# A change to a kernel

A Trainium2 kernel in raw Bass. Each change is traced through the code before it is run; then its result is given, and at the end why.

## The inputs

From the reference program:

~~~python
D_MODEL = 1024
BATCH = 1
SEQ = 128
DEPTH = 2
DEC_BATCH = 1
DEC_SEQ = 128
PAST_LEN = 128
GRID_W = 64
HEAD_DIM = 64
N_MOD = 6
RMS_EPS = 1e-6
N_ATTN_LAYERS = (DEPTH + 1) // 2
N_REC_LAYERS = DEPTH // 2
A_HEADS = D_MODEL // (2 * HEAD_DIM)
A_KV_HEADS = A_HEADS // 4
WINDOW = 128
ROPE_BASE = 10000.0
QBLK = 128
B_HEADS = D_MODEL // (2 * HEAD_DIM)
NA_ROWS = 8
NA_COLS = 16
C_DIM = D_MODEL // 2
C_SHORT = 3
C_EMB = 33
C_FFN = 64
HYENA_MIN_DECAY = math.log(1e-2) / 1.5
HYENA_MAX_DECAY = math.log(1e-2) / 0.3
D_KDIM = 128
D_VDIM = 128
D_HEADS = (D_MODEL // 2) // D_VDIM
D_CHUNK = 32
N_EXPERTS = 64
TOP_K = 8
D_EXPERT = 256
D_SHARED = 256
ROUTE_SCALE = 2.5
MOE_BLK = 128
A_Q = A_HEADS * HEAD_DIM
A_KV = A_KV_HEADS * HEAD_DIM
B_W = B_HEADS * HEAD_DIM
ATTN_SPLITS = (A_Q, A_KV, A_KV, B_W, B_W, B_W)
ATTN_IN = A_Q + 2 * A_KV + 3 * B_W
D_KTOT = D_HEADS * D_KDIM
D_VTOT = D_HEADS * D_VDIM
REC_SPLITS = (3 * C_DIM, D_KTOT, D_KTOT, D_KTOT, D_VTOT, D_VTOT)
~~~

The reference program's inputs, by name, type and shape:

~~~text
x_prompt: float32 [1, 128, 1024]
x_sample: float32 [1, 128, 1024]
cache_a_k: float32 [1, 1, 128, 2, 64]
cache_a_v: float32 [1, 1, 128, 2, 64]
cache_b_k: float32 [1, 1, 128, 8, 64]
cache_b_v: float32 [1, 1, 128, 8, 64]
state_d_fwd: float32 [1, 1, 4, 128, 128]
state_d_bwd: float32 [1, 1, 4, 128, 128]
c: float32 [1, 1024]
c_ctx: float32 [1024]
w_ada: float32 [2, 1024, 6144]
b_ada: float32 [2, 6144]
norm_mix: float32 [2, 1024]
norm_ffn: float32 [2, 1024]
w_in_attn: float32 [1, 1024, 2304]
w_out_attn: float32 [1, 1024, 1024]
sink_a: float32 [1, 8]
rpb_b: float32 [1, 8, 15, 31]
w_in_rec: float32 [1, 1024, 4096]
w_out_rec: float32 [1, 1024, 1024]
conv_w: float32 [1, 3, 1536]
conv_b: float32 [1, 1536]
filt_w1: float32 [1, 33, 64]
filt_b1: float32 [1, 64]
filt_w2: float32 [1, 64, 64]
filt_b2: float32 [1, 64]
filt_w3: float32 [1, 64, 64]
filt_b3: float32 [1, 64]
filt_freq: float32 [1, 64]
filt_w4: float32 [1, 64, 1024]
d_skip: float32 [1, 512]
lb_fwd: float32 [2, 512]
lb_bwd: float32 [2, 512]
norm_d: float32 [1, 128]
w_router: float32 [2, 1024, 64]
router_bias: float32 [2, 64]
w_gate: float32 [2, 64, 1024, 256]
w_up: float32 [2, 64, 1024, 256]
w_down: float32 [2, 64, 256, 1024]
ws_gate: float32 [2, 1024, 256]
ws_up: float32 [2, 1024, 256]
ws_down: float32 [2, 256, 1024]
final_norm: float32 [1024]
~~~

## The kernel

This version passes the check below. Parts that the changes do not touch are left out, as marked.

~~~python
from contextlib import ExitStack
import math
import numpy as np
import concourse.bass as bass
from concourse import mybir
F32 = mybir.dt.float32
BF16 = mybir.dt.bfloat16
I32 = mybir.dt.int32
U8 = mybir.dt.uint8
U32 = mybir.dt.uint32
ALU = mybir.AluOpType
ACT = mybir.ActivationFunctionType
AX = mybir.AxisListType.X
P = 128
D = 1024
KC = D // P
G = 2
# ... lines 18 to 20 left out
NE, FE = 64, 256
# ... lines 22 to 25 left out
GRID_W, NA_COLS = 64, 16
NHD = 4
LEVELS = [64, 32, 16, 8, 4, 2, 1]
MAGIC = 1.5 * 2.0 ** 23
TWO_PI = 2.0 * math.pi
# ... lines 31 to 41 stand in the diff
    out["ident"] = np.eye(P)
    def exponents(back):
        u, x = t[:, None], t[None, :]
        if back:
# ... lines 46 to 51 left out
        return np.concatenate(blocks, axis=1)
    out["expo"] = np.concatenate([exponents(False), exponents(True)], axis=1)
    out["tail"] = np.concatenate([t[:, None] > t[None, :], t[:, None] < t[None, :]], axis=1)
# ... lines 55 to 74 left out
    pos = np.stack([t // GRID_W, t % GRID_W], axis=1)
# ... lines 76 to 78 left out
    cs = np.clip(col - NA_COLS // 2, 0, GRID_W - NA_COLS)
# ... lines 80 to 85 left out
    place, at = {}, 0
# ... lines 87 to 90 left out
    return (place, np.concatenate(list(out.values()), axis=1).astype(np.float32),
            np.concatenate(masks, axis=1).astype(np.float32))
def trunk_kernel(nc, A, out, place):
# ... lines 94 to 112 left out
    J, n_jobs = {}, 0
    for name, n in stages:
        J[name] = n_jobs
        n_jobs += n
    UNITS = [(0, True, hk, 0, 4) for hk in range(2)] + [(0, False, r, 0, 4) for r in range(2)]
# ... lines 118 to 127 left out
    with ctx:
        def sb(name, shape, dt=F32):
            return ctx.enter_context(nc.sbuf_tensor(name, shape, dt))
        def sem(name):
            return ctx.enter_context(nc.semaphore(name))
# ... lines 133 to 137 left out
        hT = sb("hT", [P, KC, G * P])
        gates = sb("gates", [P, G, 2, D])
        big = sb("big", [P, 32768])
# ... lines 141 to 143 left out
        cvec = sb("cvec", [P, G, KC])
        csg = sb("csg", [P, G, KC])
        cT = sb("cT", [P, KC, GROW + 1])
        mod = sb("mod", [P, 4, KC, G])
        gain = sb("gain", [P, 4, KC])
        wr = sb("wr", [P, KC, NE])
        rbias = sb("rbias", [P, 2, NE])
        gate = sb("gate", [P, G, NE])
        rt = sb("rt", [P, G, 2, NE])
        sel = sb("sel", [P, G, NE])
        rank = sb("rank", [P, G, NE])
        csum = sb("csum", [P, G, NE])
# ... lines 156 to 163 stand in the diff
        sink = sb("sink", [P, 8])
        att_st = sb("att_st", [P, NU, 6, 4])
        fsm = sb("fsm", [64, 4])
        nd = sb("nd", [P, P])
        rows_dram = [nc.dram_tensor(f"rows{l}", [NROW, D], F32, kind="Internal").ap() for l in range(2)]
        banks = [ctx.enter_context(nc.psum_tensor(f"bank{i}", [P, 512], F32)) for i in range(8)]
        def cs(name, a=0, n=None):
            lo, hi = place[name]
            return cst[:, lo + a:(lo + a + n if n is not None else hi)]
        ident = cs("ident")
# ... lines 174 to 201 left out
        QK = hT[:, :, :].rearrange("p (b a h) t -> p b a (h t)", b=2, a=2)
        gu_slot = [big[:, k * 4096:(k + 1) * 4096].rearrange("p (a c f) -> p a c f", a=2, c=KC) for k in range(U)]
        d_slot = [big[:, 16384 + k * 2048:16384 + (k + 1) * 2048].rearrange("p (c n) -> p c n", c=2) for k in range(U)]
        acc = wk[:, 10240:12288].rearrange("p (g n) -> p g n", g=G)
        xb = wk[:, 4096:7168].bitcast(BF16).rearrange("p (g a c t) -> p g a c t", g=G, a=3, c=KC)
        hg = wk[:, 7168:7168 + 2 * KC * CAP].rearrange("p (b c t) -> p b c t", b=2, c=KC)
        sgs = wk[:, 9216:9216 + 4 * CAP].rearrange("p (b n) -> p b n", b=2)
        hs = wk[:, 9728:9728 + 4 * CAP].rearrange("p (b n) -> p b n", b=2)
        split = xn
        ys = xn
# ... lines 212 to 219 left out
        ev_done = sem("ev_done")
# ... lines 221 to 234 left out
        gu_in = [sem(f"gu_in{k}") for k in range(U)]
        d_in = [sem(f"d_in{k}") for k in range(U)]
# ... lines 237 to 239 left out
        mod_ready, gate_ready = sem("mod_ready"), sem("gate_ready")
        ssq_ready, ms_ready, rt_ready = sem("ssq_ready"), sem("ms_ready"), sem("rt_ready")
        xn_ready, x_ready = sem("xn_ready"), sem("x_ready")
        rot_ready, nab_ready = sem("rot_ready"), sem("nab_ready")
# ... lines 244 to 250 stand in the diff
        rows_out = [sem(f"rows_out{b}") for b in range(2)]
        scattered = sem("scattered")
        rows_in = [sem(f"rows_in{b}") for b in range(4)]
        flag_ready, over_done, over_free, sh_step = sem("flag_ready"), sem("over_done"), sem("over_free"), sem("sh_step")
        OV = [{k: sem(f"over{l}_{k}") for k in ("in", "gu", "sg", "step", "h", "y", "ya", "yb", "idx", "out")} for l in range(2)]
# ... lines 256 to 279 left out
        def slot(n):
# ... lines 281 to 284 left out
        def after(eng, s, n):
            if not isinstance(n, int) or n > 0:
                eng.wait_ge(s, n)
        def fill(pe, j):
            if j >= 8:
                pe.wait_ge(ev_done, j - 7)
            return banks[j % 8]
        def take(eng, j):
            eng.wait_ge(mm_done, j + 1)
            if j:
                eng.wait_ge(ev_done, j)
            return banks[j % 8]
        def drained(eng, j):
            eng.wait_ge(ev_done, j + 1)
        block = ctx.enter_context(nc.Block())
        @block.sync
        def _(sp):
            sp.dma_start(cvec[:, 0, :], A["c_ctx"].rearrange("(p c) -> p c", c=KC)).then_inc(cvec_in, 16)
            sp.dma_start(cvec[:, 1, :], A["c"].rearrange("a (p c) -> (a p) c", c=KC)).then_inc(cvec_in, 16)
            def load_tiles(a, b, early=()):
                for n in range(a, b):
                    if n >= 3 and n - 3 not in early:
                        sp.wait_ge(mm_done, tile_job[n - 3] + 1)
                    sp.dma_start(slot(n), order[n]).then_inc(wt_in[n % 3], 16)
                    if n == 0:
                        sp.dma_start(x[:, 0, :], A["x_prompt"][0]).then_inc(x_in, 16)
                        sp.dma_start(x[:, 1, :], A["x_sample"][0]).then_inc(x_in, 16)
                    if n == 1:
                        sp.dma_start(cst[:, :], A["cst"]).then_inc(cst_in, 16)
            def load_gate_up(k, wg, wu, s=None):
                for i, w in enumerate((wg, wu)):
                    sp.dma_start(gu_slot[k][:, i], w.rearrange("(p c) f -> p c f", c=KC)).then_inc(s or gu_in[k], 16)
            def load_down(k, wd, s=None):
                sp.dma_start(d_slot[k], wd.rearrange("(p c) n -> p c n", c=2)).then_inc(s or d_in[k], 16)
            def of(w, l, e):
                return A[w][l, bass.ds(e, 1)].rearrange("a k n -> (a k) n") if not isinstance(e, int) else A[w][l, e]
            for l in range(2):
                load_tiles(tiles["ada", l] + 3 * l, tiles["out", l] + 2)
                sp.wait_ge(mm_done, tile_job[tiles["out", l] + 1] + 1)
                sp.wait_ge(x_ready, 2 * l + 1)
# ... lines 325 to 331 stand in the diff
                    after(sp, gu_filled, at - U + 1)
# ... lines 333 to 352 stand in the diff
                        load_down(0, of("w_down", l, e), ov["in"])
                if l == 0:
                    load_tiles(tiles["ada", 1], tiles["ada", 1] + 1, early=range(tiles["ada", 1]))
                sp.wait_ge(over_done, l + 1)
                for n in range(G * NR):
                    g, q = n // NR, n % NR
                    src = rows_dram[l].rearrange("(t r) d -> t r d", r=NR)[g * P:(g + 1) * P, q, :]
                    sp.dma_start(rows[n], src).then_inc(rows_in[n // 4], 16)
                if l == 0:
                    load_tiles(tiles["ada", 1] + 1, tiles["ada", 1] + 3, early=range(tiles["ada", 1]))
                    sp.wait_ge(x_ready, 2)
        @block.gpsimd
        def _(pool):
            def row(src, n):
                return src.unsqueeze(0).to_broadcast([P, n])
            def after_ada(l):
                for g in range(G):
                    for i, v in enumerate((2, 5)):
                        if l and g == 0 and i == 0:
                            pool.wait_ge(x_ready, 2)
                        drained(pool, J["ada", 11, l])
                        pool.partition_broadcast(gates[:, g, i, :], adarow[GROW * g:GROW * g + 1, v * D:(v + 1) * D],
# ... lines 375 to 393 stand in the diff
                    with pool.Fori(0, NE) as e:
                        pool.wait_ge(ov["ya"], 2 * e + 2)
                        pool.wait_ge(ov["yb"], 2 * e + 2)
# ... lines 397 to 403 stand in the diff
            pool.memset(cT[:, :, :], 0.0).then_inc(c_ready, 1)
            pool.dma_start(adarow, A["b_ada"][0].unsqueeze(0).to_broadcast([GROW + 1, N_MOD * D])).then_inc(bada_in, 16)
            pool.dma_start(fw1, A["filt_w1"][0]).then_inc(filt_in, 16)
            pool.dma_start(fw2, A["filt_w2"][0]).then_inc(filt_in, 16)
            pool.dma_start(fw3, A["filt_w3"][0]).then_inc(filt_in, 16)
            for i, w in enumerate(("filt_b1", "filt_b2", "filt_b3", "filt_freq")):
                pool.dma_start(fsm[:, i:i + 1], A[w][0].unsqueeze(1), allow_slow_non_contiguous=True).then_inc(filt_in, 16)
# ... lines 411 to 429 left out
            drained(pool, J["proj0"] + 9)
# ... lines 431 to 433 left out
            pool.dma_start(adarow, A["b_ada"][1].unsqueeze(0).to_broadcast([GROW + 1, N_MOD * D])).then_inc(bada_in, 16)
# ... lines 435 to 443 left out
            for g in range(G):
                for b in range(3):
                    if n == 0:
                        drained(pool, J["proj1"] + 5)
                    pool.wait_ge(shf_zero, n + 1)
                    s, c0 = n % 2, b * 512
                    for d, lo, k in ((0, 0, 112), (0, 112, 15), (1, 0, 112), (1, 112, 15)):
                        to, of = (lo + 1, lo) if d == 0 else (lo, lo + 1)
# ... lines 452 to 475 left out
        def _(pe):
# ... lines 477 to 499 left out
            def ada(l):
# ... lines 501 to 504 left out
                for kind, i in ADA[l]:
# ... lines 506 to 528 left out
                    else:
                        pe.wait_ge(hf_ready, 4)
                        m, of = ((0, 0), (2, 1), (3, 0))[i]
# ... lines 532 to 538 left out
            def attention():
# ... lines 540 to 558 left out
                for kind, u in ATT:
                    g, is_a, half, b0, n = UNITS[u]
# ... lines 561 to 672 left out
            def positions(l):
# ... lines 674 to 680 left out
                pe.matmul(bk[:, 2 * NE:3 * NE], ones, sel[:, 1, :], start=False, stop=True).then_inc(mm_done, 1)
            def dense_gate_up(gu, done, b0=2):
                for i in range(2):
                    for f in range(2):
                        for c in range(KC):
                            w = gu[:, i, c, :].rearrange("p (j f) -> p f j", f=2)[:, f, :]
                            mm = pe.matmul(banks[b0 + i][:, f * 256:(f + 1) * 256], w, hT[:, c, :], start=(c == 0), stop=(c == KC - 1))
                mm.then_inc(done, 1)
            def dense_down(wd, done, each):
                for i in range(4):
                    g, half = i // 2, i % 2
                    for f in range(2):
                        mm = pe.matmul(banks[4 + i][:, :], hbd[:, f * 256 + g * P:f * 256 + (g + 1) * P],
                                       wd[:, f, half * 512:(half + 1) * 512], start=(f == 0), stop=(f == 1))
                    if each or i == 3:
                        mm.then_inc(done, 1)
            def shared_gate_up(l):
                drained(pe, J[f"route{l}"] + 1)
                pe.wait_ge(gu_in[0], 32 * l * (NE // U + 1) + 32)
                dense_gate_up(gu_slot[0], sh_gu, SHB[l])
            def shared_down(l):
                pe.wait_ge(sh_h, l + 1)
                pe.wait_ge(d_in[0], 16 * l * (NE // U + 1) + 16)
                pe.wait_ge(ev_done, J[f"pos{l}"] + 1)
# ... lines 705 to 788 stand in the diff
                        pe.wait_ge(ov["in"], 48 * e + 48)
                        pe.wait_ge(ov["h"], e)
                        dense_gate_up(gu_slot[0], ov["gu"])
# ... lines 792 to 794 left out
                        dense_down(d_slot[0], ov["y"], True)
            for l in range(2):
# ... lines 797 to 801 left out
                if l == 0:
                    attention()
                    ready = lambda g: drained(pe, AJ["v", NU - 1])
# ... lines 805 to 819 left out
        def _(act):
            steps = [0]
            def link(ins):
                steps[0] += 1
                ins.then_inc(act_step, 1)
                act.wait_ge(act_step, steps[0])
# ... lines 826 to 859 left out
            def softmaxes():
                for u in range(NU):
                    g, is_a, half, b0, n = UNITS[u]
# ... lines 863 to 874 left out
            def gla_gates():
# ... lines 876 to 879 left out
                for g in range(G):
# ... lines 881 to 883 left out
                    act.activation(pr[:, CF:CF + 1024], pr[:, CF:CF + 1024], ACT.Sigmoid).then_inc(sg3_ready, 1)
                    act.activation(lbt[:, 0:512] if g == 0 else ob4, pr[:, CQ:CQ + 512], ACT.Sigmoid).then_inc(sg3_ready, 1)
                    act.activation(pr[:, 1024:1536], pr[:, CG:CG + 512], ACT.Sigmoid).then_inc(sg3_ready, 1)
# ... lines 887 to 891 left out
            def gla(g):
# ... lines 893 to 895 left out
                for r in range(2):
                    for h in range(NHD):
                        for i in range(2):
                            bk = take(act, J[f"glaE{g}"] + (r * NHD + h) * 2 + i)
                            act.activation(E[:, r, h, 4 * i:4 * i + 4, :].rearrange("p l t -> p (l t)"), bk[:, :],
                                           ACT.Exp).then_inc(ev_done, 1)
                if g == 0:
                    for r in range(2):
                        bk = take(act, J["tailE"] + r)
                        act.activation(QK[:, 1, r, :], bk[:, :], ACT.Exp).then_inc(ev_done, 1)
# ... lines 906 to 909 left out
            def route(l):
                for g in range(G):
# ... lines 912 to 914 left out
                    act.activation(rt[:, g, 0, :], bk[:, 0:NE], ACT.Sigmoid).then_inc(ev_done, 1)
            def tokens(l):
                for n in range(4):
                    act.wait_ge(mm_done, J[f"tok{l}"] + n + 1)
                    bk = banks[(J[f"tok{l}"] + n) % 8]
                    act.activation(xb[:, n // 2, 0, 4 * (n % 2):4 * (n % 2) + 4, :].rearrange("p c t -> p (c t)"), bk[:, :],
                                   ACT.Copy).then_inc(split_ready, 1)
            def dense_sigmoid(s, b0=2):
                act.activation(sgd, banks[b0][:, :], ACT.Sigmoid).then_inc(s, 1)
            def experts(l):
                act.wait_ge(sh_gu, l + 1)
                dense_sigmoid(sh_sg, SHB[l])
                act.wait_ge(sh_y, l + 1)
                for half in range(2):
# ... lines 929 to 966 stand in the diff
                with act.If(act.value_load(flagi[0:1, 0:1], min_val=0, max_val=1) > 0):
                    with act.Fori(0, NE) as e:
                        act.wait_ge(ov["gu"], e + 1)
                        dense_sigmoid(ov["sg"])
                        for i in range(2):
# ... lines 972 to 974 left out
                            act.activation(ys[:, 0, i * 512:(i + 1) * 512], banks[4 + i][:, :], ACT.Copy).then_inc(ov["ya"], 1)
            act.wait_ge(cvec_in, 32)
            act.activation(csg[:, :, :], cvec[:, :, :], ACT.Sigmoid).then_inc(c_sig, 1)
            for l in range(2):
# ... lines 979 to 987 left out
                if l == 0:
                    for i in range(10):
                        n = 512 if i < 8 else 256
                        if i < G:
                            bk = take(act, J["proj0"] + i)
                            act.activation(proj[:, i, 0:512].rearrange("p (h k d) -> p k h d", k=2, d=HD),
                                           bk[:, :].rearrange("p (k h d) -> p k h d", k=2, d=HD), ACT.Copy).then_inc(ev_done, 1)
# ... lines 995 to 1015 left out
        def _(dve):
            steps = [0]
            def link(ins):
                steps[0] += 1
                ins.then_inc(dve_step, 1)
                dve.wait_ge(dve_step, steps[0])
# ... lines 1022 to 1102 left out
            def attention():
# ... lines 1104 to 1108 left out
                def scores(u):
                    g, is_a, half, b0, n = UNITS[u]
# ... lines 1111 to 1113 left out
                    if g == 1 and not is_a:
                        hs = nab.rearrange("p (b r) k -> p b r k", r=2)[:, b0:b0 + n, half, :]
# ... lines 1116 to 1123 left out
                def denominators(u):
                    g, is_a, half, b0, n = UNITS[u]
# ... lines 1126 to 1130 left out
                def values(u):
                    g, is_a, half, b0, n = UNITS[u]
# ... lines 1133 to 1135 left out
                    dve.tensor_tensor(dst, bk[:, 0:n * HD].rearrange("p (b d) -> p b d", d=HD),
                                      att_st[:, u, 5, 0:n].unsqueeze(2).to_broadcast([P, n, HD]), ALU.mult).then_inc(ev_done, 1)
                for kind, u in ATT:
                    if kind == "s":
                        scores(u)
                    elif kind == "t":
# ... lines 1142 to 1144 left out
                        dve.tensor_copy(pTbuf[:, u % 2, :], bk[:, :]).then_inc(ev_done, 1)
# ... lines 1146 to 1148 left out
            def add_out(l):
                dve.wait_ge(gate_ready, 4 * l + 4)
                for i in range(4):
# ... lines 1152 to 1154 left out
                    dve.tensor_tensor(tmp, bk[:, :], gates[:, g, 0, c], ALU.mult).then_inc(ev_done, 1)
                    drained(dve, J[f"out{l}"] + i)
                    link(dve.tensor_tensor(x[:, g, c], x[:, g, c], tmp, ALU.add))
                dve.sem_inc(x_ready, 1)
            def top8(l):
                for g in range(G):
                    drained(dve, J[f"route{l}"] + g)
# ... lines 1162 to 1166 left out
                    ins = dve.tensor_tensor(sl, sl, bi, ALU.not_equal)
                    if g == 1:
                        ins.then_inc(mask_ready, 1)
                        dve.wait_ge(mask_ready, l + 1)
                    else:
                        link(ins)
                    link(dve.tensor_tensor(gate[:, g, :], sl, sc, ALU.mult))
                    link(dve.tensor_reduce(st[:, 6:7], gate[:, g, :], AX, ALU.add))
                    link(dve.reciprocal(st[:, 7:8], st[:, 6:7]))
                    link(dve.tensor_scalar(gate[:, g, :], gate[:, g, :], st[:, 7:8], 2.5, ALU.mult, ALU.mult))
            def ranks():
                src = sel[:, :, :]
                for n, d in enumerate((1, 2, 4, 8, 16, 32)):
                    dst = (rank, csum)[n % 2][:, :, :]
                    link(dve.tensor_copy(dst[:, :, 0:d], src[:, :, 0:d]))
# ... lines 1182 to 1189 stand in the diff
                    link(dve.tensor_reduce(gate8[:, q, :], csum[:, :, :], AX, ALU.add))
            def positions(l):
# ... lines 1192 to 1200 stand in the diff
                    g, cc = n // 2, slice(4 * (n % 2), 4 * (n % 2) + 4)
                    part = [xb[:, g, a, cc, :].rearrange("p c t -> p (c t)") for a in range(3)]
                    rem = split[:, g, (n % 2) * 512:(n % 2) * 512 + 512]
                    dve.wait_ge(split_ready, 4 * l + n + 1)
                    bk = take(dve, J[f"tok{l}"] + n)
                    dve.tensor_tensor(rem, bk[:, :], part[0], ALU.subtract).then_inc(ev_done, 1)
                    drained(dve, J[f"tok{l}"] + n)
                    link(dve.tensor_copy(part[1], rem))
                    link(dve.tensor_tensor(rem, rem, part[1], ALU.subtract))
                    dve.tensor_copy(part[2], rem).then_inc(tok_ready, 1)
                dve.wait_ge(tok_ready, 4 * l + 4)
            def dense_hidden(sg, n_sg, step, n_step, done, b0=2):
                dve.wait_ge(sg, n_sg)
                dve.tensor_tensor(sgd, sgd, banks[b0][:, :], ALU.mult).then_inc(step, 1)
                dve.wait_ge(step, n_step)
                dve.tensor_tensor(hbd, sgd, banks[b0 + 1][:, :], ALU.mult).then_inc(done, 1)
            def shared_out(l):
                dve.wait_ge(sh_y, l + 1)
                for half in range(2):
                    ins = dve.tensor_copy(acc[:, 1, half * 512:(half + 1) * 512], banks[6 + half][:, :])
# ... lines 1221 to 1273 stand in the diff
                        dve.wait_ge(rows_in[(g * NR + q) // 4], 64 * (l + 1))
                        link(dve.scalar_tensor_tensor(out=acc[:, g, :], in0=rows[g * NR + q], scalar=gate8[:, q, g:g + 1],
                                                      in1=acc[:, g, :], op0=ALU.mult, op1=ALU.add))
                    link(dve.tensor_tensor(acc[:, g, :], acc[:, g, :], gates[:, g, 1, :], ALU.mult))
                    link(dve.tensor_tensor(x[:, g, :], x[:, g, :], acc[:, g, :], ALU.add))
# ... lines 1279 to 1288 stand in the diff
                    dve.tensor_scalar(over, pos[:, :, :], float(CAP) - 0.5, None, ALU.is_gt).then_inc(ov["step"], 1)
                    dve.wait_ge(ov["step"], 1)
                    dve.tensor_tensor(pos[:, :, :], rank[:, :, :], cs("tok").unsqueeze(2).to_broadcast([P, G, NE]),
                                      ALU.add).then_inc(ov["step"], 1)
                    dve.wait_ge(ov["step"], 2)
                    dve.tensor_tensor(pos[:, :, :], pos[:, :, :], over, ALU.mult).then_inc(ov["step"], 1)
                    dve.wait_ge(ov["step"], 3)
                    with dve.Fori(0, NE) as e:
# ... lines 1297 to 1303 stand in the diff
                            dve.tensor_copy(ys[:, 1, i * 512:(i + 1) * 512], banks[6 + i][:, :]).then_inc(ov["yb"], 1)
            def hyena():
                n = 0
                for g in range(G):
                    for b in range(3):
# ... lines 1309 to 1316 left out
                        for d, tap in ((0, 0), (1, 2)):
                            link(dve.tensor_tensor(shf[:, s, d, :], shf[:, s, d, :], convw[:, tap, c], ALU.mult))
                            link(dve.tensor_tensor(u, u, shf[:, s, d, :], ALU.add))
                        link(dve.tensor_tensor(u, u, convw[:, 3, c], ALU.add))
# ... lines 1321 to 1328 left out
                    dve.tensor_tensor(yi, zr[:, :], sB, ALU.mult).then_inc(ev_done, 1)
# ... lines 1330 to 1332 left out
                    dve.tensor_tensor(t, zi[:, :], sD, ALU.mult).then_inc(ev_done, 1)
                    drained(dve, j + 1)
                    dve.tensor_tensor(yi, yi, t, ALU.add).then_inc(y_spec_ready, 1)
                    y = take(dve, j + 2)
                    dve.tensor_tensor(xn[:, g, 0:512], y[:, :], proj[:, g, 0:512], ALU.mult).then_inc(ev_done, 1)
                    drained(dve, j + 2)
                dve.sem_inc(hy_done, 1)
            def gla_gates():
                dve.wait_ge(gla_in, 64)
                dve.tensor_tensor(lbt, lb1, lb0, ALU.subtract).then_inc(lbd_ready, 1)
# ... lines 1343 to 1354 left out
            def gla(g):
# ... lines 1356 to 1359 left out
                def build(lev):
# ... lines 1361 to 1368 left out
                    for dst, src, e, k in ((Q, 0, Ef, 1), (Q, 0, Eb, 0), (K, 1, Ef, 0), (K, 2, Eb, 1)):
                        ins = dve.tensor_tensor(par(dst, k), par(glaT[:, src], k), par(e, k), ALU.mult)
# ... lines 1371 to 1388 left out
                if g == 1:
                    dve.wait_ge(mm_done, J["glaS1"] + 8)
                    for r in range(2):
                        ins = dve.tensor_tensor(QK[:, 0, r, :].rearrange("p (h t) -> p h t", h=NHD), glaT[:, 0],
# ... lines 1393 to 1471 left out
~~~

## The check

Each version is built for the chip and then run in the instruction-level simulator with its race detector on. The run must end, and the outputs must be finite and agree with the reference within bounds. A version can fail by a data race, a semaphore race, a deadlock, NaN or inf, wrong values, a read of memory that it has not written, or a refusal by the build. The simulator fills memory that was never written with NaN and refuses most reads of bytes that still belong to an earlier tile. The race detector takes semaphore waits and drains, with what follows from them, as order. Queue order serves between TensorE's matmuls and transposes, except in the row-tile case below; on another engine it does not order a compute instruction's write after an earlier compute instruction's read, whatever the distance. It also counts as data races, when nothing orders them, two engines on one PSUM bank and 32-partition quadrant, reads included; two matmuls from different row tiles of one tiling mode into one bank and quadrant; and two Pool instructions in which different Q7 cores both read or both write the same 16 partitions, the cores being counted from each operand's start partition. A wait on an engine's compute instruction covers its earlier compute instructions. Most reads of SBUF or PSUM bytes last written under another tensor's name are refused, padding included.

## Change 1, to the kernel above

~~~diff
--- before.py
+++ after.py
@@ -31,11 +31,13 @@
 PI_1, PI_2 = 6.28125, 0.0019350051879882812
 PI_3 = TWO_PI - PI_1 - PI_2
 BIG = 1e30
-CAP = 48
+CAP = 128
 NR = 8
 NROW = G * P * NR
 SKIP = NROW
 U = 4
+NP = NE // 2
+V = U // 2
 def constants():
     t = np.arange(P)
     out = {}
@@ -156,8 +158,9 @@
         pos = sb("pos", [P, G, NE])
         rk = sb("rk", [P, G, NE, 2], BF16)
         gate8 = sb("gate8", [P, NR, G])
-        onehot = sb("onehot", [P, 2, G, CAP], BF16)
-        idx = sb("idx", [P, U + G], I32)
+        cnt = sb("cnt", [P, NE])
+        onehot = sb("onehot", [P, 2, 2, G, CAP], BF16)
+        idx = sb("idx", [P, 2 + G], I32)
         flag = sb("flag", [P, 2])
         flagi = sb("flagi", [P, 1], I32)
         st = sb("st", [P, 32])
@@ -244,7 +247,7 @@
         negm_ready, exp_ready, o_ready = sem("negm_ready"), sem("exp_ready"), sem("o_ready")
         split_ready, tok_ready, mask_ready = sem("split_ready"), sem("tok_ready"), sem("mask_ready")
         sh_gu, sh_sg, sh_h, sh_y, sh_out = (sem(f"sh_{k}") for k in ("gu", "sg", "h", "y", "out"))
-        oh_ready = sem("oh_ready")
+        oh_first, oh_ready = sem("oh_first"), sem("oh_ready")
         hg_filled, hga_ev, hgb_ev = sem("hg_filled"), sem("hga_ev"), sem("hgb_ev")
         gu_filled, sg_ready, hid_step, h_ready = sem("gu_filled"), sem("sg_ready"), sem("hid_step"), sem("h_ready")
         y_filled, ya_ev, yb_ev, idx_ready = sem("y_filled"), sem("ya_ev"), sem("yb_ev"), sem("idx_ready")
@@ -325,7 +328,7 @@
                 sp.wait_ge(kv_out, 64)
                 load_gate_up(0, A["ws_gate"][l], A["ws_up"][l])
                 load_down(0, A["ws_down"][l])
-                def load(e, k):
+                def load(e, p, k):
                     at = l * NE + e
                     if isinstance(e, int) and e == 0:
                         sp.wait_ge(sh_gu, l + 1)
@@ -333,20 +336,20 @@
                     load_gate_up(k, of("w_gate", l, e), of("w_up", l, e))
                     if isinstance(e, int) and e == 0:
                         sp.wait_ge(sh_y, l + 1)
-                    after(sp, y_filled, at - U + 1)
+                    after(sp, y_filled, l * NP + p - V + 1)
                     load_down(k, of("w_down", l, e))
                 for e in (1, 2, 3, 0):
-                    load(e, e)
+                    load(e, e // 2, e)
                 with sp.Fori(1, NE // U) as i:
                     for k in range(U):
-                        load(U * i + k, k)
+                        load(U * i + k, V * i + k // 2, k)
                 sp.wait_ge(flag_ready, l + 1)
                 if l == 0:
-                    sp.wait_ge(y_filled, (l + 1) * NE)
-                sp.wait_ge(ya_ev, (l + 1) * NE)
+                    sp.wait_ge(y_filled, (l + 1) * NP)
+                sp.wait_ge(ya_ev, (l + 1) * NP)
                 ov = OV[l]
                 with sp.If(sp.value_load(flagi[0:1, 0:1], min_val=0, max_val=1) > 0):
-                    sp.wait_ge(y_filled, (l + 1) * NE)
+                    sp.wait_ge(y_filled, (l + 1) * NP)
                     with sp.Fori(0, NE) as e:
                         sp.wait_ge(ov["y"], 4 * e)
                         load_gate_up(0, of("w_gate", l, e), of("w_up", l, e), ov["in"])
@@ -375,19 +378,19 @@
                                                  channels=P).then_inc(gate_ready, 1)
             bound = pool.to_reg(NROW - 1)
             def experts(l):
-                def scatter(e, b, k):
-                    at = l * NE + e
+                def scatter(p, b):
+                    at = l * NP + p
                     after(pool, ya_ev, at + 1)
                     after(pool, yb_ev, at + 1)
                     after(pool, idx_ready, at + 1)
                     pool.sem_inc(scattered, 1)
-                    pool.indirect_dma_start(rows_dram[l], bass.IndirectOffsetOnAxis(ap=idx[0:CAP, k:k + 1].bitcast(U32), axis=0),
+                    pool.indirect_dma_start(rows_dram[l], bass.IndirectOffsetOnAxis(ap=idx[0:CAP, b:b + 1].bitcast(U32), axis=0),
                                             ys[0:CAP, b, :], None, bounds_check=bound, oob_is_err=False).then_inc(rows_out[b], 16)
-                with pool.Fori(0, NE // U) as i:
-                    for k in range(U):
-                        scatter(U * i + k, k % 2, k)
+                with pool.Fori(0, NP // V) as i:
+                    for j in range(V):
+                        scatter(V * i + j, j)
                 for b in range(2):
-                    pool.wait_ge(rows_out[b], 16 * (l + 1) * NE // 2)
+                    pool.wait_ge(rows_out[b], 16 * (l + 1) * NP // 2)
                 pool.wait_ge(flag_ready, l + 1)
                 ov = OV[l]
                 with pool.If(pool.value_load(flagi[0:1, 0:1], min_val=0, max_val=1) > 0):
@@ -397,7 +400,7 @@
                         pool.wait_ge(ov["idx"], e + 1)
                         pool.sem_inc(scattered, 1)
                         for g in range(G):
-                            pool.indirect_dma_start(rows_dram[l], bass.IndirectOffsetOnAxis(ap=idx[:, U + g:U + g + 1].bitcast(U32), axis=0),
+                            pool.indirect_dma_start(rows_dram[l], bass.IndirectOffsetOnAxis(ap=idx[:, 2 + g:3 + g].bitcast(U32), axis=0),
                                                     ys[:, g, :], None, bounds_check=bound, oob_is_err=False).then_inc(ov["out"], 16)
                         pool.wait_ge(ov["out"], 32 * e + 32)
                 pool.sem_inc(over_done, 1)
@@ -705,84 +708,69 @@
                 dense_down(d_slot[0], sh_y, False)
             def experts(l):
                 extra = l + 1
-                def gather(e, b):
-                    at = l * NE + e
+                def gather(p, e, b):
+                    at = l * NP + p
                     after(pe, oh_ready, at + 1)
                     after(pe, hga_ev, at)
                     after(pe, hgb_ev, at)
+                    after(pe, idx_ready, at - 1)
                     for c in range(KC):
                         o = banks[c // 4][:, (c % 4) * CAP:(c % 4 + 1) * CAP]
                         for n in range(2 * 3):
-                            pe.matmul(o, xb[:, n // 3, n % 3, c, :], onehot[:, b, n // 3, :], start=(n == 0), stop=(n == 5))
-                    for g in range(G):
-                        mm = pe.matmul(banks[1][0:CAP, 4 * CAP:4 * CAP + 2], onehot[:, b, g, :],
-                                       rk[:, g, bass.ds(e, 1), :].rearrange("p a n -> p (a n)"), start=(g == 0), stop=(g == 1))
+                            pe.matmul(o, xb[:, n // 3, n % 3, c, :], onehot[:, b, 1, n // 3, :], start=(n == 0), stop=(n == 5))
+                    for n in range(4):
+                        g, second = n // 2, n % 2
+                        mm = pe.matmul(banks[6 + b][0:CAP, 0:2], onehot[:, b, second, g, :],
+                                       rk[:, g, bass.ds(e + second, 1), :].rearrange("p a n -> p (a n)"), start=(n == 0), stop=(n == 3))
                     mm.then_inc(hg_filled, 1)
-                def gate_up(e, b, k):
-                    at = l * NE + e
-                    after(pe, hga_ev, at + 1)
-                    after(pe, hgb_ev, at + 1)
-                    after(pe, h_ready, at - 1)
-                    arrived(gu_in[k], 32, e, k)
+                def gate_up(p, e, b, k, it):
+                    after(pe, hga_ev, l * NP + p + 1)
+                    after(pe, hgb_ev, l * NP + p + 1)
+                    after(pe, h_ready, l * NE + e - 1)
+                    arrived(gu_in[k], 32, it, k)
                     for i in range(2):
                         for f in range(2):
-                            o = banks[2 + b][:, (2 * i + f) * CAP:(2 * i + f + 1) * CAP]
+                            o = banks[2 + k % 2][:, (2 * i + f) * CAP:(2 * i + f + 1) * CAP]
                             for c in range(KC):
                                 w = gu_slot[k][:, i, c, :].rearrange("p (j f) -> p f j", f=2)[:, f, :]
                                 mm = pe.matmul(o, w, hg[:, b, c, :], start=(c == 0), stop=(c == KC - 1))
                     mm.then_inc(gu_filled, 1)
-                def down(e, b, k):
-                    at = l * NE + e
-                    after(pe, h_ready, at + 1)
-                    after(pe, ya_ev, at - 1)
-                    after(pe, yb_ev, at - 1)
-                    arrived(d_in[k], 16, e, k)
+                def down(p, j, it, back=0):
+                    at = l * NP + p
+                    after(pe, h_ready, 2 * at + 2)
+                    after(pe, ya_ev, at)
+                    after(pe, yb_ev, at)
+                    for q in range(2):
+                        arrived(d_in[2 * j + q], 16, it, 2 * j + q, back)
                     for half in range(2):
-                        for f in range(2):
-                            mm = pe.matmul(banks[4 + 2 * b + half][0:CAP, :], hs[:, b, f * CAP:(f + 1) * CAP],
-                                           d_slot[k][:, f, half * 512:(half + 1) * 512], start=(f == 0), stop=(f == 1))
+                        for n in range(4):
+                            q, f = n // 2, n % 2
+                            mm = pe.matmul(banks[4 + half][0:CAP, :], hs[:, q, f * CAP:(f + 1) * CAP],
+                                           d_slot[2 * j + q][:, f, half * 512:(half + 1) * 512], start=(n == 0), stop=(n == 3))
                     mm.then_inc(y_filled, 1)
-                def arrived(s, n, e, k):
-                    i = (e - k) // U if isinstance(e, int) else None
-                    fills = l * (NE // U) + (extra if k == 0 else 0) + 1
-                    pe.wait_ge(s, n * (i + fills) if i is not None else (e_iter[0] * n + n * fills))
-                e_iter = [None]
-                def step(e, k, first=False, last=False):
-                    if not last:
-                        gather(e + 1, (k + 1) % 2)
-                    gate_up(e, k % 2, k)
-                    if not first:
-                        if k == 0 and e_iter[0] is not None:
-                            down_prev(e)
-                        else:
-                            down(e - 1, (k + 1) % 2, (k - 1) % U)
-                def down_prev(e):
-                    at = l * NE + e - 1
-                    pe.wait_ge(h_ready, at + 1)
-                    pe.wait_ge(ya_ev, at - 1)
-                    pe.wait_ge(yb_ev, at - 1)
-                    pe.wait_ge(d_in[U - 1], e_iter[0] * 16 + 16 * (l * (NE // U)))
-                    for half in range(2):
-                        for f in range(2):
-                            mm = pe.matmul(banks[6 + half][0:CAP, :], hs[:, 1, f * CAP:(f + 1) * CAP],
-                                           d_slot[U - 1][:, f, half * 512:(half + 1) * 512], start=(f == 0), stop=(f == 1))
-                    mm.then_inc(y_filled, 1)
+                def arrived(s, n, it, k, back=0):
+                    fills = l * (NE // U) + (extra if k == 0 else 0) + 1 - back
+                    pe.wait_ge(s, it * n + n * fills)
+                def steps_of(i, first=False, last=False):
+                    for j in range(V):
+                        p, e = V * i + j, U * i + 2 * j
+                        if not (last and j == V - 1):
+                            gather(p + 1, e + 2, (j + 1) % 2)
+                        if not (first and j == 0):
+                            down(p - 1, (j - 1) % V, i, back=(1 if j == 0 else 0))
+                        for q in range(2):
+                            gate_up(p, e + q, j, 2 * j + q, i)
                 pe.wait_ge(sh_out, 2 * l + 2)
                 pe.wait_ge(tok_ready, 4 * l + 4)
-                gather(0, 0)
-                for k in range(U):
-                    step(k, k, first=(k == 0))
-                with pe.Fori(1, NE // U - 1) as i:
-                    e_iter[0] = i
-                    for k in range(U):
-                        step(U * i + k, k)
-                e_iter[0] = None
-                for k in range(U):
-                    step(NE - U + k, k, last=(k == U - 1))
-                down(NE - 1, 1, U - 1)
+                gather(0, 0, 0)
+                steps_of(0, first=True)
+                with pe.Fori(1, NP // V - 1) as i:
+                    steps_of(i)
+                steps_of(NP // V - 1, last=True)
+                down(NP - 1, V - 1, NP // V - 1)
                 pe.wait_ge(flag_ready, l + 1)
-                pe.wait_ge(ya_ev, (l + 1) * NE)
-                pe.wait_ge(yb_ev, (l + 1) * NE)
+                pe.wait_ge(ya_ev, (l + 1) * NP)
+                pe.wait_ge(yb_ev, (l + 1) * NP)
                 ov = OV[l]
                 with pe.If(pe.value_load(flagi[0:1, 0:1], min_val=0, max_val=1) > 0):
                     with pe.Fori(0, NE) as e:
@@ -929,38 +917,36 @@
                     ins = act.activation(acc[:, 0, half * 512:(half + 1) * 512], banks[4 + half][:, :], ACT.Copy)
                     if half:
                         ins.then_inc(sh_out, 1)
-                def half_a(e, b):
-                    at = l * NE + e
+                def half_a(p, b):
+                    at = l * NP + p
                     after(act, hg_filled, at + 1)
-                    after(act, gu_filled, at - 1)
+                    after(act, gu_filled, 2 * at - 2)
                     act.activation(hg[:, b, 0:4, :], banks[0][:, 0:4 * CAP].rearrange("p (c t) -> p c t", c=4),
                                    ACT.Copy).then_inc(hga_ev, 1)
-                def sig(e, b):
+                def sig(e, q):
                     after(act, gu_filled, l * NE + e + 1)
-                    act.activation(sgs[:, b, :], banks[2 + b][:, 0:2 * CAP], ACT.Sigmoid).then_inc(sg_ready, 1)
-                def rows_a(e, b, sent):
-                    after(act, y_filled, l * NE + e + 1)
+                    act.activation(sgs[:, q, :], banks[2 + q][:, 0:2 * CAP], ACT.Sigmoid).then_inc(sg_ready, 1)
+                def rows_a(p, b, sent):
+                    after(act, y_filled, l * NP + p + 1)
                     after(act, rows_out[b], sent)
-                    act.activation(ys[0:CAP, b, 0:512], banks[4 + 2 * b][0:CAP, :], ACT.Copy).then_inc(ya_ev, 1)
-                def steps_of(e0, first=False, last=False, i=None):
-                    for k in range(U):
-                        e = e0 + k
-                        if not (last and k == U - 1):
-                            half_a(e + 1, (k + 1) % 2)
-                        sig(e, k % 2)
-                        if not (first and k == 0):
-                            rows_a(e - 1, (k + 1) % 2, sent_before(e, i, k))
-                def sent_before(e, i, k):
-                    done = 16 * l * NE // 2
-                    if i is None:
-                        return done + 16 * ((e - 1) // 2)
-                    return i * (16 * U // 2) + (done + 16 * ((k - 1) // 2))
+                    act.activation(ys[0:CAP, b, 0:512], banks[4][0:CAP, :], ACT.Copy).then_inc(ya_ev, 1)
+                def sent(i, j):
+                    return i * 16 + 16 * (l * NP // 2 + j // V)
+                def steps_of(i, first=False, last=False):
+                    for j in range(V):
+                        p = V * i + j
+                        if not (last and j == V - 1):
+                            half_a(p + 1, (j + 1) % 2)
+                        if not (first and j == 0):
+                            rows_a(p - 1, (j + 1) % 2, sent(i, j - 1))
+                        for q in range(2):
+                            sig(2 * p + q, q)
                 half_a(0, 0)
                 steps_of(0, first=True)
-                with act.Fori(1, NE // U - 1) as i:
-                    steps_of(U * i, i=i)
-                steps_of(NE - U, last=True)
-                rows_a(NE - 1, 1, 16 * l * NE // 2 + 16 * ((NE - 1) // 2))
+                with act.Fori(1, NP // V - 1) as i:
+                    steps_of(i)
+                steps_of(NP // V - 1, last=True)
+                rows_a(NP - 1, V - 1, sent(NP // V - 1, V - 1))
                 act.wait_ge(flag_ready, l + 1)
                 act.wait_ge(over_free, l + 1)
                 ov = OV[l]
@@ -1182,8 +1168,12 @@
                     link(dve.tensor_tensor(dst[:, :, d:NE], src[:, :, d:NE], src[:, :, 0:NE - d], ALU.add))
                     src = dst
                 link(dve.tensor_tensor(rank[:, :, :], csum[:, :, :], sel[:, :, :], ALU.subtract))
-                link(dve.tensor_copy(rk[:, :, :, 0], cs("tok").unsqueeze(2).to_broadcast([P, G, NE])))
-                link(dve.tensor_copy(rk[:, :, :, 1], rank[:, :, :]))
+                r4 = rank[:, :, :].rearrange("p g (a q) -> p g a q", q=2)
+                k4 = rk[:, :, :, :].rearrange("p g (a q) n -> p g a q n", q=2)
+                link(dve.memset(rk[:, :, :, :], 0.0))
+                link(dve.tensor_copy(k4[:, :, :, 1, 0], cs("tok").unsqueeze(2).to_broadcast([P, G, NP])))
+                link(dve.tensor_copy(k4[:, :, :, 1, 1], r4[:, :, :, 1]))
+                link(dve.tensor_tensor(k4[:, :, :, 0, 1], r4[:, :, :, 0], r4[:, :, :, 1], ALU.subtract))
                 for q in range(NR):
                     link(dve.tensor_scalar(csum[:, :, :], rank[:, :, :], float(q), None, ALU.is_equal))
                     link(dve.tensor_tensor(csum[:, :, :], csum[:, :, :], gate[:, :, :], ALU.mult))
@@ -1192,9 +1182,16 @@
                 bk = take(dve, J[f"pos{l}"])
                 link(dve.scalar_tensor_tensor(out=pos[:, :, :], in0=bk[:, 0:2 * NE].rearrange("p (g e) -> p g e", g=G), scalar=1.0,
                                               in1=sel[:, :, :], op0=ALU.add, op1=ALU.mult))
+                dve.tensor_copy(cnt[:, :], bk[:, 2 * NE:3 * NE]).then_inc(ev_done, 1)
+                drained(dve, J[f"pos{l}"])
+                def of(t, q):
+                    return t.rearrange("p g (a q) -> p g a q", q=2)[:, :, :, q]
+                first = cnt[:, :].rearrange("p (a q) -> p a q", q=2)[:, :, 0].unsqueeze(1).to_broadcast([P, G, NP])
+                link(dve.tensor_tensor(csum[:, :, 0:NP], of(sel[:, :, :], 1), first, ALU.mult))
+                link(dve.tensor_tensor(of(pos[:, :, :], 1), of(pos[:, :, :], 1), csum[:, :, 0:NP], ALU.add))
                 link(dve.tensor_scalar(pos[:, :, :], pos[:, :, :], 1.0, None, ALU.subtract))
-                dve.tensor_reduce(flag[:, 0:1], bk[:, 2 * NE:3 * NE], AX, ALU.max).then_inc(ev_done, 1)
-                dve.wait_ge(ev_done, J[f"pos{l}"] + 1)
+                link(dve.tensor_reduce(csum[:, 0, 0:NP], cnt[:, :].rearrange("p (a q) -> p a q", q=2), AX, ALU.add))
+                link(dve.tensor_reduce(flag[:, 0:1], csum[:, 0, 0:NP], AX, ALU.max))
                 dve.tensor_scalar(flagi[:, :], flag[:, 0:1], float(CAP), None, ALU.is_gt).then_inc(flag_ready, 1)
             def tokens(l):
                 for n in range(4):
@@ -1221,53 +1218,63 @@
                     if half:
                         ins.then_inc(sh_out, 1)
             def experts(l):
-                def columns(e, b):
-                    at = l * NE + e
+                def columns(p, e, b):
+                    at = l * NP + p
                     after(dve, hg_filled, at - 1)
                     for g in range(G):
-                        ins = dve.tensor_scalar(onehot[:, b, g, :], cs("slot"), pos[:, g, bass.ds(e, 1)], None, ALU.is_equal)
+                        ins = dve.tensor_scalar(onehot[:, b, 0, g, :], cs("slot"), pos[:, g, bass.ds(e, 1)], None, ALU.is_equal)
+                    ins.then_inc(oh_first, 1)
+                    after(dve, oh_first, at + 1)
+                    for g in range(G):
+                        ins = dve.scalar_tensor_tensor(out=onehot[:, b, 1, g, :], in0=cs("slot"), scalar=pos[:, g, bass.ds(e + 1, 1)],
+                                                       in1=onehot[:, b, 0, g, :], op0=ALU.is_equal, op1=ALU.add)
                     ins.then_inc(oh_ready, 1)
-                def half_b(e, b, k, sent):
-                    at = l * NE + e
+                def row_numbers(p, b, sent):
+                    after(dve, hg_filled, l * NP + p + 1)
+                    after(dve, rows_out[b], sent)
+                    dve.tensor_scalar(idx[0:CAP, b:b + 1], banks[6 + b][0:CAP, 0:1], banks[6 + b][0:CAP, 1:2], float(SKIP),
+                                      ALU.add, ALU.add).then_inc(idx_ready, 1)
+                def half_b(p, b):
+                    at = l * NP + p
                     after(dve, hg_filled, at + 1)
-                    after(dve, gu_filled, at - 1)
+                    after(dve, gu_filled, 2 * at - 2)
+                    dve.tensor_copy(hg[:, b, 4:8, :], banks[1][:, 0:4 * CAP].rearrange("p (c t) -> p c t", c=4)).then_inc(hgb_ev, 1)
+                def hidden(e, q):
+                    at, bk = l * NE + e, banks[2 + q]
+                    after(dve, sg_ready, at + 1)
+                    s3 = sgs[:, q, :].rearrange("p (f t) -> p f t", f=2)
+                    dve.scalar_tensor_tensor(out=s3, in0=cs("slot").unsqueeze(1).to_broadcast([P, 2, CAP]), scalar=cnt[:, bass.ds(e - q, 1)],
+                                             in1=s3, op0=(ALU.is_lt, ALU.is_ge)[q], op1=ALU.mult).then_inc(hid_step, 1)
+                    after(dve, hid_step, 2 * at + 1)
+                    dve.tensor_tensor(sgs[:, q, :], sgs[:, q, :], bk[:, 0:2 * CAP], ALU.mult).then_inc(hid_step, 1)
+                    after(dve, hid_step, 2 * at + 2)
+                    dve.tensor_tensor(hs[:, q, :], sgs[:, q, :], bk[:, 2 * CAP:4 * CAP], ALU.mult).then_inc(h_ready, 1)
+                def rows_b(p, b, sent):
+                    after(dve, y_filled, l * NP + p + 1)
                     after(dve, rows_out[b], sent)
-                    dve.tensor_scalar(idx[0:CAP, k:k + 1], banks[1][0:CAP, 4 * CAP:4 * CAP + 1], idx_hi[:, 0:1], float(SKIP),
-                                      ALU.add, ALU.add).then_inc(idx_ready, 1)
-                    dve.tensor_copy(hg[:, b, 4:8, :], banks[1][:, 0:4 * CAP].rearrange("p (c t) -> p c t", c=4)).then_inc(hgb_ev, 1)
-                idx_hi = banks[1][0:CAP, 4 * CAP + 1:4 * CAP + 2]
-                def hidden(e, b):
-                    at = l * NE + e
-                    after(dve, sg_ready, at + 1)
-                    dve.tensor_tensor(sgs[:, b, :], sgs[:, b, :], banks[2 + b][:, 0:2 * CAP], ALU.mult).then_inc(hid_step, 1)
-                    after(dve, hid_step, at + 1)
-                    dve.tensor_tensor(hs[:, b, :], sgs[:, b, :], banks[2 + b][:, 2 * CAP:4 * CAP], ALU.mult).then_inc(h_ready, 1)
-                def rows_b(e, b, sent):
-                    after(dve, y_filled, l * NE + e + 1)
-                    after(dve, rows_out[b], sent)
-                    dve.tensor_copy(ys[0:CAP, b, 512:1024], banks[5 + 2 * b][0:CAP, :]).then_inc(yb_ev, 1)
-                def sent(i, e):
-                    done = 16 * l * NE // 2 + 16 * (e // 2)
-                    return done if i is None else i * (16 * U // 2) + done
-                def steps_of(e0, first=False, last=False, i=None):
-                    for k in range(U):
-                        e = e0 + k
-                        ek = e if i is None else k
-                        if not (last and k >= U - 2):
-                            columns(e + 2, k % 2)
-                        if not (last and k == U - 1):
-                            half_b(e + 1, (k + 1) % 2, (k + 1) % U, sent(i, ek - 1))
-                        hidden(e, k % 2)
-                        if not (first and k == 0):
-                            rows_b(e - 1, (k + 1) % 2, sent(i, ek - 1))
-                columns(0, 0)
-                columns(1, 1)
-                half_b(0, 0, 0, 16 * l * NE // 2)
+                    dve.tensor_copy(ys[0:CAP, b, 512:1024], banks[5][0:CAP, :]).then_inc(yb_ev, 1)
+                def sent(i, j):
+                    return i * 16 + 16 * (l * NP // 2 + j // V)
+                def steps_of(i, first=False, last=False):
+                    for j in range(V):
+                        p = V * i + j
+                        if not last:
+                            columns(p + 2, 2 * p + 4, j)
+                        row_numbers(p, j, sent(i, j))
+                        if not (last and j == V - 1):
+                            half_b(p + 1, (j + 1) % 2)
+                        if not (first and j == 0):
+                            rows_b(p - 1, (j + 1) % 2, sent(i, j - 1))
+                        for q in range(2):
+                            hidden(2 * p + q, q)
+                columns(0, 0, 0)
+                columns(1, 2, 1)
+                half_b(0, 0)
                 steps_of(0, first=True)
-                with dve.Fori(1, NE // U - 1) as i:
-                    steps_of(U * i, i=i)
-                steps_of(NE - U, last=True)
-                rows_b(NE - 1, 1, sent(None, NE - 1))
+                with dve.Fori(1, NP // V - 1) as i:
+                    steps_of(i)
+                steps_of(NP // V - 1, last=True)
+                rows_b(NP - 1, V - 1, sent(NP // V - 1, V - 1))
                 overflow(l)
                 for g in range(G):
                     for q in range(NR):
@@ -1279,10 +1286,10 @@
                 dve.sem_inc(x_ready, 1)
             def overflow(l):
                 ov = OV[l]
-                dve.wait_ge(yb_ev, (l + 1) * NE)
+                dve.wait_ge(yb_ev, (l + 1) * NP)
                 dve.wait_ge(flag_ready, l + 1)
                 for b in range(2):
-                    dve.wait_ge(rows_out[b], 16 * (l + 1) * NE // 2)
+                    dve.wait_ge(rows_out[b], 16 * (l + 1) * NP // 2)
                 dve.sem_inc(over_free, 1)
                 with dve.If(dve.value_load(flagi[0:1, 0:1], min_val=0, max_val=1) > 0):
                     over = csum[:, :, :]
@@ -1297,7 +1304,7 @@
                         dense_hidden(ov["sg"], e + 1, ov["step"], e + 4, ov["h"])
                         dve.wait_ge(ov["out"], 32 * e)
                         for g in range(G):
-                            ins = dve.tensor_scalar(idx[:, U + g:U + g + 1], pos[:, g, bass.ds(e, 1)], float(SKIP), None, ALU.add)
+                            ins = dve.tensor_scalar(idx[:, 2 + g:3 + g], pos[:, g, bass.ds(e, 1)], float(SKIP), None, ALU.add)
                         ins.then_inc(ov["idx"], 1)
                         for i in range(2):
                             dve.wait_ge(ov["y"], 4 * e + 3 + i)
~~~

### Trace

1. The diff in order.
- Constants: CAP 48→128, NP=32, V=2.
- Buffers: new `cnt`, wider `onehot` ([b, first/union, g, t]), `idx` narrowed to 2+G; new semaphore `oh_first`.
- SP: `load` waits `y_filled` in pairs; tail waits use NP.
- Pool: `scatter` per pair; overflow idx columns 2+g.
- PE: gather per pair with row numbers in banks 6+b; gate_up in banks 2/3; down sums both experts in banks 4/5 and precedes gate_up; one `arrived` formula.
- ACT: half_a and rows_a per pair, sig per expert.
- DVE: `rk` coded by difference; `positions` adds the first expert's count and fills `cnt`; `columns` builds two one-hots; `row_numbers` is split off; `hidden` masks; `sent` is rewritten; overflow waits use NP.

2. Do the views of wk hold CAP=128? `hg` = 7168 + 2*8*128 = 9216. `sgs` = 9216 + 512 = 9728. `hs` = 9728 + 512 = 10240, where `acc` begins. `xb` ends at 7168. They abut exactly. The views `sgd` and `hbd` are not printed; even if they shared these columns, the first expert writes follow `sh_out`, after the shared expert's uses.

3. SBUF growth: `onehot` goes from 384 to 2048 bytes, `cnt` adds 256, `idx` loses 8, and a slot constant of width CAP would add 320. That is about 2.2 KiB. The total cannot be formed because several allocations are left out; a small H risk stays. The definition of "slot" is also hidden; a width of CAP is assumed by old and new lines alike.

4. PSUM extents: gather fills banks[0] and [1] with 4*128 = 512 fp32 each, a full bank. Row numbers therefore moved to banks[6+b] columns 0:2. gate_up uses (2i+f)*128 up to 512. down writes [128,512] in banks 4 and 5. All matmuls stay in one bank, and every accumulation group closes before the next in its bank starts, so `first_mm` clearing harms nothing.

5. Slot numbering. pos = (before+1)*sel, then odd experts add sel*cnt_first, then minus 1. Unselected tokens give -1. With counts 30 and 35 the first takes slots 0..29 and the second 30..64. `cnt` is copied from columns 2NE:3NE, the ones-matmul total, before ev_done is raised, and `drained` precedes its reads. Each csum reuse is under `link`. The flag is the maximum pair sum > 128. Overflow selects pos > 127.5 for each expert's own tokens, consistent with the pair numbering.

6. Row numbers. Even rk = (0, r0-r1), odd rk = (tok, r1). `onehot[b,0]` is the first expert and `onehot[b,1]` is the union. A first-expert slot gives 0+tok and (r0-r1)+r1 = r0; a second-expert slot gives tok and r1; an empty slot gives 0, then SKIP, beyond `bound`. Are bf16 values exact? Ranks and differences are small; tok is in the old encoding, its definition unseen. The `memset` covers the remaining component. A token chosen by both experts holds two different slots, so the union stays 0/1. Correct.

7. Mask. `hidden(2p+q, q)` reads cnt[e-q], the first expert's count for both. q=0 keeps slot < cnt, q=1 keeps slot >= cnt. The mask multiplies the sigmoid, then gate and up. Slots past the total have zero tokens, so hidden is 0. down sums q=0 and q=1, so each slot keeps only its own expert. Operands: two SBUF tensors, one SBUF pointer scalar; PSUM enters as one tensor input in the following ops. `row_numbers` reads one PSUM tensor with a PSUM pointer scalar, which the Trainium skill's PSUM page does not count as a second tensor. Legal.

8. PE order in step p: gather(p+1), down(p-1), gate_up(2p), gate_up(2p+1). Is `hs[q]` overwritten too early? hidden(2p) waits sg_ready, from sig(2p), which waits gu_filled 2p+1; gate_up(2p) follows down(p-1) on PE. The moved down closes that. sgs[q]: gate_up(2p) waits h_ready 2p-1, hence hidden(2p-2) finished. hg[b]: half_a(p) waits gu_filled 2p-2, that is both gate_ups of pair p-2. Safe.

9. Banks 6/7: gather(p) waits idx_ready p-1, so row_numbers(p-2) is done. Banks 0/1: hga_ev and hgb_ev ≥ p. Banks 4/5: down(p) waits ya_ev and yb_ev ≥ p, pair p-1 evacuated. Banks 2/3: h_ready ≥ e-1, and sig and hidden are chained by sg_ready. Entry waits sh_out and tok_ready, covering shared-expert and token banks. In overflow, PE waits yb_ev, which follows all row_numbers on DVE. No bank is open to two engines.

10. onehot WAR and RAW: columns(p) waits hg_filled ≥ p-1, so gather(p-2) has finished; that gather waited oh_ready, so DVE's own read of onehot[b,0] is also over. The union reads after `after(dve, oh_first, at+1)`. For p=0 in layer 1 at=32: hg_filled ≥ 31, pair 30, same buffer 0. Good.

11. `arrived`. Slot 0, l=0, it=0: fills = 0+1+1 = 2, gu wait 64 (shared plus expert 0). Slot 3, it=7: 32*8. Layer 1 slot 0, it=0: 16+2+1 = 19 fills; loaded: 17 in layer 0, one shared, one expert = 19. down at j=0 trip i uses slots 2,3 with back=1: i fills. The final down(31,1,15) wants 16 fills. Right.

12. `sent`. rows at j=0, trip i: 16(i-1), pairs 1..2i-3 on b=1, count i-1. At i=1, l=0 the wait is ≥ 0, harmless. j=1: 16i, pairs 0..2i-2. Last: 16*15, pairs 1..29. row_numbers(2i) and (2i+1) both want 16i, matching i earlier scatters each. Totals 16*(l+1)*16. Each idx column and ys half waits for its previous DMA in full, with a semaphore per b.

13. Deadlock? DVE step p: columns(p+2) wants gather(p), row_numbers(p) wants scatter(p-2), which needs rows_a/rows_b(p-2) from step p-1. half_b(p+1) wants gather(p+1), first in PE step p; that wants hgb_ev p+1, columns(p+1) and idx_ready p, all from DVE step p-1. down(p-1) wants hidden(2p-1), step p-1. ACT matches. SP: load(4i+2) wants y_filled ≥ 2i, down(2i-1), in PE step 2i before gate_up(4i), which needs only slots 2,3 of the previous round. No cycle.

14. Loop ends: columns in trip 14 reach pairs 30 and 31; trip 15 issues none; gather(31, 62) is issued at j=0 of trip 15. Counts per layer: 32 hg_filled, 64 gu_filled, 32 y_filled, 32 idx_ready. hid_step is two per expert, awaited as 2at+1 and 2at+2.

15. Weighing: no fault follows from the printed lines. The riskiest new access is the single-buffered `hs` reuse across pairs, closed by down being issued before gate_up on PE together with sig's wait on gu_filled. Remaining doubt lies in hidden allocations and constants. A pass is forecast.

Verdict before the run: it passes the check (chance of passing: 85 in 100).

### Result

The version passed the check.

## Why change 1 passed

A near version deadlocked:

~~~text
DeadlockException: Deadlock detected!
simulate(): machine quiescent with 49 timeline(s) still parked — deadlock:
  core 0 I-159: parked on SemWait { wait: SyncWait { sync_type: semaphore, id: 163, ant_name: Some("y_filled"), wait_mode: sem_ge_reg, wait_value: None, wait_reg: Some("SP_tmp_128") }, receive_overhead_ns: 0 }
  core 0 I-1749: parked on SemWait { wait: SyncWait { sync_type: semaphore, id: 158, ant_name: Some("hgb_ev"), wait_mode: sem_ge_reg, wait_value: None, wait_reg: Some("PE_tmp_1745") }, receive_overhead_ns: 29 }
~~~

From that version to this one:

~~~diff
--- before.py
+++ after.py
@@ -714,4 +714,5 @@
                     after(pe, hga_ev, at)
                     after(pe, hgb_ev, at)
+                    after(pe, idx_ready, at - 1)
                     for c in range(KC):
                         o = banks[c // 4][:, (c % 4) * CAP:(c % 4 + 1) * CAP]
@@ -1229,11 +1230,13 @@
                                                        in1=onehot[:, b, 0, g, :], op0=ALU.is_equal, op1=ALU.add)
                     ins.then_inc(oh_ready, 1)
-                def half_b(p, b, sent):
+                def row_numbers(p, b, sent):
+                    after(dve, hg_filled, l * NP + p + 1)
+                    after(dve, rows_out[b], sent)
+                    dve.tensor_scalar(idx[0:CAP, b:b + 1], banks[6 + b][0:CAP, 0:1], banks[6 + b][0:CAP, 1:2], float(SKIP),
+                                      ALU.add, ALU.add).then_inc(idx_ready, 1)
+                def half_b(p, b):
                     at = l * NP + p
                     after(dve, hg_filled, at + 1)
                     after(dve, gu_filled, 2 * at - 2)
-                    after(dve, rows_out[b], sent)
-                    dve.tensor_scalar(idx[0:CAP, b:b + 1], banks[6 + b][0:CAP, 0:1], banks[6 + b][0:CAP, 1:2], float(SKIP),
-                                      ALU.add, ALU.add).then_inc(idx_ready, 1)
                     dve.tensor_copy(hg[:, b, 4:8, :], banks[1][:, 0:4 * CAP].rearrange("p (c t) -> p c t", c=4)).then_inc(hgb_ev, 1)
                 def hidden(e, q):
@@ -1258,6 +1261,7 @@
                         if not last:
                             columns(p + 2, 2 * p + 4, j)
+                        row_numbers(p, j, sent(i, j))
                         if not (last and j == V - 1):
-                            half_b(p + 1, (j + 1) % 2, sent(i, j + 1))
+                            half_b(p + 1, (j + 1) % 2)
                         if not (first and j == 0):
                             rows_b(p - 1, (j + 1) % 2, sent(i, j - 1))
@@ -1266,5 +1270,5 @@
                 columns(0, 0, 0)
                 columns(1, 2, 1)
-                half_b(0, 0, sent(0, 0))
+                half_b(0, 0)
                 steps_of(0, first=True)
                 with dve.Fori(1, NP // V - 1) as i:
~~~

The weak point is where the DVE waits for a row buffer's previous scatter. `scatter(p-2)` needs `rows_b(p-2)`, which DVE issues in step p-1. `row_numbers(p, j, sent(i, j))` stands in step p, behind that copy, so its wait on `rows_out[b]` can be met.

The near version had this wait inside `half_b`, one pair ahead. In step 1, `half_b(2, 0, sent(0, 2))` wanted `rows_out[0]` ≥ 16, the scatter of pair 0. That scatter needs `rows_b(0)`, which stood later in the same DVE step. DVE therefore waited on its own later instruction and never raised `hgb_ev` to 3. The message fits: PE is parked on `hgb_ev`, likely at `gather(3)`, and SP on `y_filled`, likely for down(1), which PE had not reached. The rule comes from the code: one engine's stream cannot pass a wait that only its own later instruction feeds.

Once the row-number read is split off, `hgb_ev` still covers it: `row_numbers(p-2)` stands before `half_b(p-1)` on DVE, and `gather(p)` waits for the latter's `hgb_ev`. `after(pe, idx_ready, at - 1)` states the same order directly: `gather(p)` waits until `row_numbers(p-2)` has finished. Removing only that line was not run.

On a chip. No chip run of this version is shown, and a pass in the simulator leaves that open.

The trace in hindsight. The forecast was right. Step 13 decided it: "row_numbers(p) wants scatter(p-2), which needs rows_a/rows_b(p-2) from step p-1". Steps 9 and 12 add the bank guard and the counts; for `row_numbers(2i)` and `row_numbers(2i+1)`, 16i on each buffer recounts correctly. Step 15 ranks `hs` reuse as the riskiest access, while the near run shows the scatter wait was the fragile place; step 13 had closed it. Steps 2 and 3 rested on the unseen `sgd`, `hbd`, slot constant and SBUF total, and step 6 on the unseen token encoding; the pass settles these doubts for the simulator.

To carry over. When a software-pipelined loop works one item ahead, check that each wait on a buffer's previous use needs only copies issued earlier on the same engine. When a read is split from the copy that signalled it, check that the bank's next writer still waits on the read or on a later compute instruction of the same engine.
